# A change to a kernel

A Trainium2 kernel in raw Bass. Each change is traced through the code before it is run; then its result is given, and at the end why.

## The inputs

From the reference program:

~~~python
D_MODEL = 1024
BATCH = 1
SEQ = 1024
DEPTH = 1
PLE_DIM = 256
EPS = 1e-6
HG_HEADS = 4
HG_DK = 128
HG_DV = 128
HG_WIDTH = HG_HEADS * HG_DK
HG_CHUNK = 64
RET_HEADS = 4
RET_DK = 128
RET_DV = 256
RET_QK_WIDTH = RET_HEADS * RET_DK
RET_V_WIDTH = RET_HEADS * RET_DV
RET_CHUNK = 128
ROPE_BASE = 10000.0
IN_SPLITS = [HG_WIDTH, HG_WIDTH, HG_WIDTH, HG_WIDTH,
             RET_QK_WIDTH, RET_QK_WIDTH, RET_V_WIDTH, RET_V_WIDTH,
             D_MODEL, D_MODEL]
IN_TOTAL = sum(IN_SPLITS)
N_GROUPS = 4
EXPERTS_PER_GROUP = 8
N_EXPERTS = N_GROUPS * EXPERTS_PER_GROUP
TOP_K_IN_GROUP = 2
D_EXPERT = 256
kernel_name = 'hybrid_hgrn2_retention_hmoe_block'
_drawn_inputs = setup_inputs
def setup_inputs(seed: int = 0) -> dict:
    key = jax.random.key(seed)
    ks = jax.random.split(key, 24)
    f32 = jnp.float32
    def nrm(k, shape, fan):
        return jax.random.normal(k, shape, f32) * (fan ** -0.5)
    def gain(k, shape):
        return 1.0 + 0.02 * jax.random.normal(k, shape, f32)
    return {
        'x': jax.random.normal(ks[0], (BATCH, SEQ, D_MODEL), f32),
        'p': jax.random.normal(ks[1], (DEPTH, BATCH, SEQ, PLE_DIM), f32),
        'mix_norm': gain(ks[2], (DEPTH, D_MODEL)),
        'w_in': nrm(ks[3], (DEPTH, D_MODEL, IN_TOTAL), D_MODEL),
        'hg_lb_logits': 0.5 * jax.random.normal(ks[4], (DEPTH + 1, HG_WIDTH), f32),
        'hg_norm': gain(ks[5], (DEPTH, HG_DV)),
        'ret_norm': gain(ks[6], (DEPTH, RET_DV)),
        'w_branch_a': nrm(ks[7], (DEPTH, HG_WIDTH, D_MODEL), HG_WIDTH),
        'w_branch_b': nrm(ks[8], (DEPTH, RET_V_WIDTH, D_MODEL), RET_V_WIDTH),
        'w_out': nrm(ks[9], (DEPTH, D_MODEL, D_MODEL), D_MODEL),
        'ffn_norm': gain(ks[10], (DEPTH, D_MODEL)),
        'w_router_group': nrm(ks[11], (DEPTH, D_MODEL, N_GROUPS), D_MODEL),
        'b_router_group': 0.01 * jax.random.normal(ks[12], (DEPTH, N_GROUPS), f32),
        'w_router_expert': nrm(ks[13], (DEPTH, D_MODEL, N_EXPERTS), D_MODEL),
        'b_router_expert': 0.01 * jax.random.normal(ks[14], (DEPTH, N_EXPERTS), f32),
        'w_expert_gate': nrm(ks[15], (DEPTH, N_EXPERTS, D_MODEL, D_EXPERT), D_MODEL),
        'w_expert_up': nrm(ks[16], (DEPTH, N_EXPERTS, D_MODEL, D_EXPERT), D_MODEL),
        'w_expert_down': nrm(ks[17], (DEPTH, N_EXPERTS, D_EXPERT, D_MODEL), D_EXPERT),
        'ple_norm': gain(ks[18], (DEPTH, D_MODEL)),
        'w_ple_gate': nrm(ks[19], (DEPTH, D_MODEL, D_MODEL), D_MODEL),
        'w_ple_proj': nrm(ks[20], (DEPTH, PLE_DIM, D_MODEL), PLE_DIM),
        'final_norm': gain(ks[21], (D_MODEL,)),
    }
def setup_inputs(seed=0):
    import zlib
    import numpy as np
    out = dict(_drawn_inputs(seed))
    spreads = {}
    factors = {'hg_norm': 10.97,
     'ret_norm': 11.892,
     'b_router_group': 6.343,
     'b_router_expert': 14.468,
     'ple_norm': 64.0,
     'final_norm': 7.563,
     'ffn_norm': 3.167}
    for name, (base, spread) in spreads.items():
        noise = np.random.default_rng([zlib.crc32(name.encode()), seed]).standard_normal(out[name].shape)
        drawn = base * np.exp(spread * noise) if base else spread * noise
        out[name] = __import__('jax').numpy.asarray(drawn.astype(out[name].dtype))
    for name, factor in factors.items():
        out[name] = (out[name] * factor).astype(out[name].dtype)
    return out
~~~

## The kernel

This version passes the check below. Parts that the changes do not touch are left out, as marked.

~~~python
from contextlib import ExitStack
import numpy as np
import concourse.bass as bass
import concourse.mybir as mybir
F32 = mybir.dt.float32
F32R = mybir.dt.float32r
I32 = mybir.dt.int32
ALU = mybir.AluOpType
ACT = mybir.ActivationFunctionType
AX = mybir.AxisListType
P = 128
S = 1024
D = 1024
KT = D // P
TT = S // P
HALF = 512
EPS = 1e-6
HG_HEADS, HG_DK, HG_DV = 4, 128, 128
HG_CHUNK = 64
HG_NC = S // HG_CHUNK
RET_HEADS, RET_DK, RET_DV = 4, 128, 256
HG_W = HG_HEADS * HG_DV
RET_QK = RET_HEADS * RET_DK
RET_V = RET_HEADS * RET_DV
VW = HG_W + RET_V
HQ, HF, HI, HGATE = 0, HG_W, 2 * HG_W, 3 * HG_W
RQ = 4 * HG_W
RK = RQ + RET_QK
RV = RK + RET_QK
RGATE = RV + RET_V
GA = RGATE + RET_V
GB = GA + D
# ... lines 33 to 36 left out
DE = 256
PAIRS = 2 * S
OVER = (PAIRS - 1) // P
# ... lines 40 to 44 left out
CHUNKS = 3 * EXPERTS
# ... lines 46 to 50 left out
class Steps:
    def __init__(self, eng, sem, base=0):
        self.eng, self.sem, self.base, self.n = eng, sem, base, 0
    def add(self, ins):
# ... lines 55 to 57 left out
    def wait(self, n=None):
        self.eng.wait_ge(self.sem, self.base + (self.n if n is None else n))
# ... lines 60 to 62 left out
def over(eng, n, body):
    body(0)
    if n > 2:
        with eng.Fori(1, n - 1) as i:
            body(i)
    if n > 1:
        body(n - 1)
def at(i, n):
    return isinstance(i, int) and i == n
def first(i):
    return at(i, 0)
def bc(ap, dim, n):
    a = ap.unsqueeze(dim)
    shape = list(a.shape)
    shape[dim] = n
    return a.to_broadcast(shape)
class Memory:
# ... lines 80 to 85 left out
    def __init__(self, nc, stage):
        self.nc, self.stage, self.ctx = nc, stage, ExitStack()
# ... lines 88 to 91 left out
    def sb(self, name, shape, dt=F32):
        return self.ctx.enter_context(self.nc.sbuf_tensor(f"{self.stage}_{name}", shape, dt))
    def ps(self, name, shape):
        return self.ctx.enter_context(self.nc.psum_tensor(f"{self.stage}_{name}", shape, F32))
    def sem(self, name):
        self.sems.append(self.nc.alloc_semaphore(f"{self.stage}_{name}"))
# ... lines 98 to 193 stand in the diff
        nc.tensor.matmul(out, sh, mh, start=(k == 0), stop=False)
        nc.tensor.matmul(out, sh, ml, start=False, stop=False)
# ... lines 196 to 207 stand in the diff
        return (raw or m.sb(name + "_raw", [P, 2, kt, w]), m.sb(name + "_hi", [P, 2, kt, w], F32R),
                m.sb(name + "_lo", [P, 2, kt, w], F32R))
    def ask(self, sp, blocks, sources, loaded):
        sp.wait_ge(self.lo_ok, blocks)
        for u in range(2):
            sp.dma_start(self.raw[:, u], sources[u]).then_inc(loaded[u], 16)
    def load(self, sp, i, u, src, kt=KT):
        if first(i) and self.asked:
            return
        if not first(i):
            sp.wait_ge(self.lo_ok, 2 * i - 1 + u)
        sp.dma_start(self.raw[:, u, 0:kt], src).then_inc(self.loaded[u], 16)
    def split_hi(self, act, i, u, kt=KT):
        act.wait_ge(self.loaded[u], 16 * i + 16)
        if not first(i):
            act.wait_ge(self.used, self.per * (2 * i - 1 + u))
        self.nc.scalar.copy(self.hi[:, u, 0:kt], self.raw[:, u, 0:kt]).then_inc(self.hi_ok, 1)
    def split_lo(self, dve, i, u, kt=KT):
# ... lines 226 to 314 stand in the diff
    return [w_in[:, :, c:c + P] for c in cols]
def project_block(nc, pe, ring, kept, i, u, sums, per_done, then=None):
    pe.wait_ge(ring.lo_ok, 2 * i + u + 1)
    for half in range(2):
        cols = slice(half * HALF, (half + 1) * HALF)
        mm = three_passes(nc, sums[:, half, :],
                          [(ring.hi[:, u, k, :], ring.lo[:, u, k, :], kept["hT_hi"][:, k, cols],
                            kept["hT_lo"][:, k, cols]) for k in range(KT)])
    mm.then_inc(per_done, 1)
def hgrn_heads(nc, dram, kept):
    NL = len(LEVELS)
    with Memory(nc, "hgrn") as m:
        ga, gb_, gc = m.sb("sig_z", [P, S]), m.sb("sig_minus_z", [P, S]), m.sb("sig_q", [P, S])
        q, k, b = m.sb("q", [P, S]), m.sb("k", [P, S]), m.sb("b", [P, S])
        X = m.sb("scaled", [P, 3, S])
# ... lines 330 to 341 left out
        sums = m.ps("sums", [P, 2, 2, HALF])
        pairs = m.ps("pairs", [P, 2, TT, HG_CHUNK])
        kv = m.ps("kv", [P, 4, P])
        outs = m.ps("outs", [P, 4, HG_DV])
        consts, bound_d, bound, zeroed = m.sem("consts"), m.sem("bound_d"), m.sem("bound"), m.sem("zeroed")
        projected = m.sem("projected")
# ... lines 348 to 350 left out
        paired, masked = m.sem("paired"), m.sem("masked")
        since, tail_sub, tail = m.sem("since"), m.sem("tail_sub"), m.sem("tail")
        q_in_ok, k_out_ok = m.sem("q_in_ok"), m.sem("k_out_ok")
        k_turned, k_tok_ok = m.sem("k_turned"), m.sem("k_tok_ok")
# ... lines 355 to 361 stand in the diff
        block = m.block()
        @block.sync
        def _(sp):
            sp.dma_start(masks[:], dram["hg_masks"]).then_inc(consts, 16)
            sp.dma_start(reset[:], dram["hg_reset"]).then_inc(consts, 16)
            sp.dma_start(logits[:], dram["hg_lb_logits"]).then_inc(consts, 16)
# ... lines 368 to 370 left out
            ring.ask(sp, 2 * HG_HEADS, first_weights(dram, "reten"), kept["asked"]["reten"])
        @block.gpsimd
        def _(pool):
            def head(i):
                if not first(i):
                    pool.wait_ge(out_ok, 2 * i)
                nc.gpsimd.tensor_copy(v[:], values[:, :, bass.ds(i * HG_DV, HG_DV)]).then_inc(v_ok, 1)
# ... lines 378 to 385 stand in the diff
            act.wait_ge(bound, 2)
            def level(i, l):
                act.wait_ge(sub, 2 * NL * i + 2 * l + 2)
                nc.scalar.activation(X[:, l % 3, :], X[:, l % 3, :], ACT.Exp).then_inc(expd, 1)
            def gates(i):
                if not first(i):
# ... lines 392 to 394 left out
                act.wait_ge(projected, 2 * i + 1)
                nc.scalar.activation(ga[:], sums[:, 1].rearrange("p a b -> p (a b)"), ACT.Sigmoid).then_inc(sig, 1)
                nc.scalar.activation(gb_[:], sums[:, 1].rearrange("p a b -> p (a b)"), ACT.Sigmoid,
                                     scale=-1.0).then_inc(sig, 1)
                act.wait_ge(sig, 4 * i + 1)
                nc.scalar.activation(ga[:], ga[:], ACT.Ln, bias=lb[:, 1, bass.ds(i, 1)],
                                     scale=lb[:, 2, bass.ds(i, 1)]).then_inc(sig, 1)
# ... lines 402 to 407 left out
                act.wait_ge(projected, 2 * i + 2)
                nc.scalar.activation(gc[:], sums[:, 0].rearrange("p a b -> p (a b)"), ACT.Sigmoid).then_inc(sig, 1)
            gates(0)
            def head(i):
                def keys(half):
                    act.wait_ge(k_turned, 2 * i + half + 1)
                    nc.scalar.copy(k_tok[:, 4 * half:4 * half + 4, :], kv[:]).then_inc(k_tok_ok, 1)
# ... lines 415 to 426 left out
                for half in range(2):
                    act.wait_ge(out_ok, 2 * i + half + 1)
                    nc.scalar.copy(values[:, 4 * half:4 * half + 4, bass.ds(i * HG_DV, HG_DV)],
                                   outs[:]).then_inc(out_stored, 1)
            over(act, HG_HEADS, head)
        @block.vector
        def _(dve):
# ... lines 434 to 441 stand in the diff
            dve.wait_ge(bound, 2)
            def halves(t, h):
                v = t.rearrange("p (n two h) -> p n two h", two=2, h=h)
                return v[:, :, 0, :], v[:, :, 1, :]
            def exponents(l):
# ... lines 447 to 450 left out
                nc.vector.tensor_tensor(x_upper, upper, ref, ALU.subtract).then_inc(sub, 1)
                nc.vector.tensor_tensor(x_lower, ref, lower, ALU.subtract).then_inc(sub, 1)
            def gated(i):
                dve.wait_ge(sig, 4 * i + 2)
                nc.vector.tensor_scalar(k[:], gb_[:], lb[:, 2, bass.ds(i, 1)], None, ALU.mult).then_inc(qk, 1)
                dve.wait_ge(sig, 4 * i + 3)
                nc.vector.tensor_tensor_scan(b[:], reset[:], ga[:], 0.0, ALU.mult, ALU.add).then_inc(qk, 1)
# ... lines 458 to 461 left out
                nc.vector.tensor_tensor(ga[:].rearrange("p (n c) -> p n c", c=HG_CHUNK),
                                        bv[:, :, HG_CHUNK - 1:HG_CHUNK].to_broadcast([P, HG_NC, HG_CHUNK]), bv,
                                        ALU.subtract).then_inc(tail_sub, 1)
                dve.wait_ge(sig, 4 * i + 4)
                nc.vector.tensor_tensor(q[:], sums[:, 0].rearrange("p a b -> p (a b)"), gc[:], ALU.mult).then_inc(qk, 1)
            gated(0)
            def head(i):
                dve.wait_ge(qk, 3 * i + 3)
                def products(l):
                    h = LEVELS[l]
                    x_lower, x_upper = halves(X[:, l % 3, :], h)
                    dve.wait_ge(expd, NL * i + l + 1)
                    nc.vector.tensor_tensor(x_upper, x_upper, halves(q[:], h)[1], ALU.mult).then_inc(mul, 1)
                    nc.vector.tensor_tensor(x_lower, x_lower, halves(k[:], h)[0], ALU.mult).then_inc(mul, 1)
                def mask(n):
# ... lines 477 to 481 left out
                    nc.vector.copy_predicated(scores[:], bc(masks[:, l, :], 1, TT), pairs[:, n % 2]).then_inc(masked, 1)
                def states(g):
                    dve.wait_ge(kv_ok, 2 * i + g + 1)
                    for c in range(8 * g, min(8 * g + 8, SU)):
                        if c:
                            dve.wait_ge(state_ok, SU * i + c)
                        nc.vector.scalar_tensor_tensor(
                            out=state[:, c + 1, :], in0=state[:, c, :],
                            scalar=ends[:, c:c + 1],
                            in1=(kv, outs)[c % 2][:, (c // 2) % 4, :], op0=ALU.mult, op1=ALU.add).then_inc(state_ok, 1)
# ... lines 492 to 528 left out
        def _(pe):
# ... lines 530 to 539 left out
            def head(i):
                def pair(n):
# ... lines 542 to 618 left out
def retention_heads(nc, dram, kept):
    NC = TT
    with Memory(nc, "reten") as m:
        raw = m.sb("raw", [P, 2, S])
# ... lines 623 to 634 left out
        sums = m.ps("sums", [P, 2, 2, HALF])
        keys_ps = m.ps("keys", [P, 4, P])
        pairs = m.ps("pairs", [P, 4, P])
        kv = m.ps("kv", [P, 2, RET_DV])
        outs = m.ps("outs", [P, 2, RET_DV])
        consts, zeroed = m.sem("consts"), m.sem("zeroed")
        projected, copied, swap_ok = m.sem("projected"), m.sem("copied"), m.sem("swap_ok")
# ... lines 642 to 646 left out
        ring = Ring(nc, m, KT, P, projected, slots=kept["weight_slots"], asked=kept["asked"]["reten"])
        values, ident = kept["values"], kept["ident"]
        w_in = dram["w_in"].rearrange("(k p) c -> p k c", p=P)
        SU = NC - 1
        H = P // 2
        block = m.block()
        @block.sync
        def _(sp):
# ... lines 655 to 669 left out
        def _(pool):
            def head(i):
                if not first(i):
                    pool.wait_ge(out_ok, 4 * i)
                nc.gpsimd.tensor_copy(v[:], values[:, :, bass.ds(HG_W + i * RET_DV, RET_DV)]).then_inc(v_ok, 1)
            over(pool, RET_HEADS, head)
        @block.scalar
        def _(act):
# ... lines 678 to 680 left out
            def head(i):
# ... lines 682 to 691 left out
                def keys(half):
                    act.wait_ge(consts, 16 * 6)
                    act.wait_ge(k_turned, 2 * i + half + 1)
                    nc.scalar.activation(k_tok[:, 4 * half:4 * half + 4, :], keys_ps[:], ACT.Copy,
                                         scale=to_state[:, bass.ds(i, 1)]).then_inc(k_tok_ok, 1)
# ... lines 697 to 810 left out
def gate_heads(nc, dram, kept):
    NJ = VW // P
    HG_PAIRS = HG_W // (2 * P)
    HEADS = HG_HEADS + RET_HEADS
    with Memory(nc, "gate") as m:
        values, y_hi, y_lo, ident = kept["values"], kept["y_hi"], kept["y_lo"], kept["ident"]
        sq = m.sb("sq", [P, VW])
        mean, root, rstd = (m.sb(n, [P, TT, HEADS]) for n in ("mean", "root", "rstd"))
        hg_gain, ret_gain = m.sb("hg_gain", [P, 1]), m.sb("ret_gain", [P, 2])
        scaled = m.sb("scaled", [P, TT, P])
# ... lines 821 to 823 left out
        turned = m.ps("turned", [P, 2, TT, P])
        consts = m.sem("consts")
        squared, reduced = m.sem("squared"), m.sem("reduced")
        means, rooted, rstd_ok = m.sem("means"), m.sem("rooted"), m.sem("rstd_ok")
        projected, scaled_ok, turned_ok = m.sem("projected"), m.sem("scaled_ok"), m.sem("turned_ok")
        silu_ok, y_ok, hi_ok, lo_ok = m.sem("silu_ok"), m.sem("y_ok"), m.sem("hi_ok"), m.sem("lo_ok")
        ring = Ring(nc, m, KT, P, projected, slots=kept["weight_slots"], asked=kept["asked"]["gate"])
        w_in = dram["w_in"].rearrange("(k p) c -> p k c", p=P)
        block = m.block()
# ... lines 833 to 846 left out
            def pair(i):
                for u in range(2):
                    col = HGATE + (2 * i + u) * P if is_hg(i) else RGATE + (2 * i + u - HG_W // P) * P
                    ring.load(sp, i, u, w_in[:, :, bass.ds(col, P)])
# ... lines 851 to 900 left out
            def scale(i, u):
                t = 2 * i + u
                if not (first(i) and u == 0):
                    dve.wait_ge(turned_ok, t)
                head = bass.ds(t, 1) if is_hg(i) else bass.ds(i - HG_PAIRS + HG_HEADS, 1)
                nc.vector.tensor_tensor(scaled[:], values[:, :, bass.ds(t * P, P)],
                                        rstd[:, :, head].to_broadcast([P, TT, P]), ALU.mult).then_inc(scaled_ok, 1)
# ... lines 908 to 947 left out
    def __init__(self, nc, start):
        self.nc, self.start = nc, start
    def at(self, name, kib, shape, dt=F32):
        return self.nc.alloc_sbuf_tensor_at(f"two_{name}", shape, dt, offset=self.start + int(kib * 1024))
    def pair(self, name, kib, shape):
        return self.at(name + "_raw", kib, shape), self.at(name + "_lo", kib, shape, F32R)
class ExpertRing:
    def __init__(self, nc, m, board):
        self.nc = nc
        self.slots = [board.pair(f"chunk{n}", kib, [P, CHUNK]) for n, kib in enumerate(RAW_AT)]
        self.his = [board.at(f"hi{n}", kib, [P, CHUNK], F32R) for n, kib in enumerate(HI_AT)]
        self.landed = [m.sem(f"landed{n}") for n in range(SLOTS)]
        self.hi_ok, self.lo_ok, self.used = m.sem("ring_hi_ok"), m.sem("ring_lo_ok"), m.sem("ring_used")
# ... lines 961 to 976 left out
    def low(self, n):
        return self.slots[n % SLOTS][1]
    def high(self, n):
        return self.his[n % HI_SLOTS]
    def load(self, sp, dram, n):
        if n >= SLOTS:
            sp.wait_ge(self.used, n - SLOTS + 1)
        c = self.chunk_at(n)
        sp.dma_start(self.raw(n)[:], dram["w_e"][c * P:(c + 1) * P, :]).then_inc(self.landed[n % SLOTS], 16)
    def wait_landed(self, eng, n):
        eng.wait_ge(self.landed[n % SLOTS], 16 * (n // SLOTS) + 16)
    def split_hi(self, act, n):
        self.wait_landed(act, n)
        if n >= HI_SLOTS:
            act.wait_ge(self.used, n - HI_SLOTS + 1)
        self.nc.scalar.copy(self.high(n)[:], self.raw(n)[:]).then_inc(self.hi_ok, 1)
    def split_lo(self, dve, n):
        dve.wait_ge(self.hi_ok, n + 1)
        self.nc.vector.tensor_tensor(self.low(n)[:], self.raw(n)[:], self.high(n)[:].bitcast(F32),
                                     ALU.subtract).then_inc(self.lo_ok, 1)
def second_part(nc, dram, kept, out):
    KA, KB = HG_W // P, RET_V // P
    R = GROUPS + EXPERTS
    T, G, E, N = TT, GROUPS, EXPERTS, PER_GROUP
    KD = DE // P
    KP = PLE // P
    last = KT - 1
    with Memory(nc, "two") as m:
        board = Board(nc, kept["start"])
        ident = kept["ident"]
        m.sb("room", [P, int(ROOM * 256)])
        banks = m.ps("banks", [P, 8, HALF])
# ... lines 1009 to 1014 left out
        ring = Ring(nc, m, KT, P, multiplied, per=2, slots=kept["weight_slots"], asked=kept["merge_asked"])
        w_in = dram["w_in"].rearrange("(k p) c -> p k c", p=P)
# ... lines 1017 to 1027 left out
        x_in = [m.sem(f"x_in{t}") for t in range(TT)]
# ... lines 1029 to 1031 left out
        whole = board.at("whole", 72, [P, 2, KT, P])
        rows = board.at("rows", 80, [P, 2, D])
        sq = board.at("sq", 136, [P, D])
        gain_row = board.at("gain_row", 140, [P, D])
# ... lines 1036 to 1039 left out
        either, since = board.at("either", 145.8125, [P, T, E]), board.at("since", 146.8125, [P, T - 1, E])
# ... lines 1041 to 1054 left out
        dst, tok = board.at("dst", 203.78125, [P, E], I32), board.at("tok", 203.90625, [P, E], I32)
# ... lines 1056 to 1064 left out
        stat = board.at("stat", 205.5, [P, 8, T])
        ple_gain = board.at("ple_gain", 205.75, [P, KT])
        consts, late_consts = m.sem("consts"), m.sem("late_consts")
        gained_r = m.sem("gained_r")
        turned_ok, copied, routed = m.sem("turned_ok"), m.sem("copied"), m.sem("routed")
        summed, mean_ok, rooted, rstd_ok = m.sem("summed"), m.sem("mean_ok"), m.sem("rooted"), m.sem("rstd_ok")
# ... lines 1071 to 1079 left out
        hT_hi, hT_lo = board.at("hT2_hi", 42, [P, 2, KD, P], F32R), board.at("hT2_lo", 44, [P, 2, KD, P], F32R)
# ... lines 1081 to 1085 left out
        hT_hi_ok, hT_lo_ok, y_ok = m.sem("hT_hi_ok"), m.sem("hT_lo_ok"), m.sem("y_ok")
# ... lines 1087 to 1111 left out
        rows_in, stored = [m.sem(f"rows_in{u}") for u in range(2)], [m.sem(f"stored{u}") for u in range(2)]
# ... lines 1113 to 1117 left out
        block = m.block()
        def slot(c, n):
            return 2 * c + n // 2, n % 2
        def products(c, n, half):
            return 8 * c + 2 * n + half + 1
# ... lines 1123 to 1194 left out
            def statistics(t):
                dve.wait_ge(summed, 2 * t + 2)
                V.tensor_scalar(stat[:, 2, t:t + 1], stat[:, 0, t:t + 1], stat[:, 1, t:t + 1], EPS,
                                ALU.add, ALU.add).then_inc(mean_ok, 1)
                dve.wait_ge(rooted, t + 1)
                V.reciprocal(stat[:, 4, t:t + 1], stat[:, 3, t:t + 1]).then_inc(rstd_ok, 1)
# ... lines 1201 to 1394 left out
            def low(t):
                dve.wait_ge(t_hi_ok, t + 1)
                V.tensor_tensor(t_lo[:, t % 2].rearrange("p k t -> p (k t)"), banks_at(0, 2),
                                t_hi[:, t % 2].bitcast(F32).rearrange("p k t -> p (k t)"), ALU.subtract).then_inc(t_lo_ok, 1)
# ... lines 1399 to 1441 left out
            def load(c, n):
                i, u = slot(c, n)
                src = [w_in[:, :, bass.ds(GA + c * P, P)], w_in[:, :, bass.ds(GB + c * P, P)],
                       w_a[:, :, bass.ds(c * P, P)], w_b[:, :, bass.ds(c * P, P)]][n]
                ring.load(sp, i, u, src, kts[n])
# ... lines 1447 to 1569 left out
            def square(t, half):
                act.wait_ge(evicted, 8 + t + 1 if half else 4 + t // 2 + 1)
                if t or half:
                    act.wait_ge(summed, 2 * t + half)
                cols = slice(half * HALF, (half + 1) * HALF)
                A.activation(sq[:, cols], x2[:, t, cols], ACT.Square, scale=D ** -0.5,
                             accum_out=stat[:, half, t:t + 1]).then_inc(summed, 1)
            def copy(t, part):
                act.wait_ge(turned_ok, 2 * t + part + 1)
                if t >= 2:
                    act.wait_ge(routed, t - 1)
                A.copy(whole[:, t % 2, 4 * part:4 * part + 4, :], banks[:, part, :].rearrange("p (k t) -> p k t", t=P)
                       ).then_inc(copied, 1)
# ... lines 1583 to 1604 left out
            def store(e):
                act.wait_ge(chunks.used, chunks.place_of(e, 2) + 1)
                if e >= YS:
                    act.wait_ge(scattered[e % YS], 16 * (e // YS))
                for half in range(2):
                    A.copy(y[:, e % YS, half * HALF:(half + 1) * HALF], banks[:, 5 + half, :]).then_inc(y_ok, 1)
# ... lines 1611 to 1665 left out
            def high(t):
                act.wait_ge(turned3, t + 1)
                if t >= 2:
                    act.wait_ge(gate_mm, 2 * t - 2)
                A.copy(t_hi[:, t % 2].rearrange("p k t -> p (k t)"), banks_at(0, 2)).then_inc(t_hi_ok, 1)
# ... lines 1671 to 1757 left out
        def _(pe):
            def tile(c):
# ... lines 1760 to 1769 left out
                for n, (j0, kt) in enumerate(((0, KA), (KA, KB))):
# ... lines 1771 to 1774 left out
                    for half in range(2):
                        sums = banks[:, 4 + 2 * n + half, :].rearrange("p (a b) -> p a b", b=P)
# ... lines 1777 to 1782 left out
            def project(n, t, sums, waits=False):
                for k in range(KT):
# ... lines 1785 to 1788 left out
                    hi, lo = (a[:, k, t * P:(t + 1) * P] for a in (m_hi, m_lo))
# ... lines 1790 to 1806 left out
            def turn(t, part):
# ... lines 1808 to 1840 left out
            def slots(a, b):
# ... lines 1842 to 1870 left out
            def gate_up(u, part, hi, lo):
                sums = banks[:, 2 + u, :]
                for j in range(KT // 2):
                    k = part * KT // 2 + j
                    cols = slice(j * 2 * DE, (j + 1) * 2 * DE)
# ... lines 1876 to 1883 left out
            def down(u, hi, lo):
                for half in range(2):
                    parts = []
                    for k in range(KD):
                        cols = slice(k * D + half * HALF, k * D + (half + 1) * HALF)
# ... lines 1889 to 1906 left out
            for e in range(EXPERTS):
# ... lines 1908 to 1919 left out
                if e:
                    pe.wait_ge(hT_lo_ok, e)
                turn_h(e % 2).then_inc(h_turned, 1)
            last_down(EXPERTS - 1)
            def over_slots():
                pe.wait_ge(over_placed, marks["over"])
# ... lines 1926 to 1930 left out
            def spill(j):
# ... lines 1932 to 1934 left out
                pe.wait_ge(o["w_lo"], 3 * j + 3)
# ... lines 1936 to 1940 left out
                pe.wait_ge(o["hT_lo"], j + 1)
                down(0, chunks.his[2], chunks.low(95)).then_inc(chunks.used, 1)
                pe.wait_ge(o["y"], 2 * j + 2)
            further(pe, over_slots, spill)
            def proj(t):
# ... lines 1946 to 1950 left out
                for half in range(2):
                    cols = slice(half * HALF, (half + 1) * HALF)
# ... lines 1953 to 1963 left out
            def gate_half(t, half):
                u, cols = t % 2, slice(half * HALF, (half + 1) * HALF)
                sums = banks[:, 2 + half, :]
# ... lines 1967 to 1987 left out
def shape_constants():
# ... lines 1989 to 2002 left out
    scale = RET_DK ** -0.5
# ... lines 2004 to 2016 left out
def build(nc, dram, out):
    dram = dict(dram)
    Memory.sems.clear()
# ... lines 2020 to 2022 left out
    with Memory(nc, "kept") as top:
        kept = {"ident": top.sb("ident", [P, P])}
        with Memory(nc, "mix") as mix:
            kept["start"] = nc.sbuf_base
            kept["hT_hi"] = mix.sb("hT_hi", [P, KT, S], F32R)
            kept["hT_lo"] = mix.sb("hT_lo", [P, KT, S], F32R)
            kept["weight_slots"] = Ring.slots(mix, KT, P, "w")
            kept["asked"] = {stage: [mix.sem(f"{stage}_asked{u}") for u in range(2)]
                             for stage in ("hgrn", "reten", "gate")}
            kept["merge_asked"] = [nc.alloc_semaphore(f"merge_asked{u}") for u in range(2)]
# ... lines 2033 to 2043 stand in the diff
            kept["y_lo"] = mix.sb("y_lo", [P, VW // P, S], F32R)
            gate_heads(nc, dram, kept)
            Memory.recycle(nc)
            second_part(nc, dram, kept, out)
def layout(x, p, mix_norm, w_in, hg_lb_logits, hg_norm, ret_norm, w_branch_a, w_branch_b, w_out,
           ffn_norm, w_router_group, b_router_group, w_router_expert, b_router_expert,
           w_expert_gate, w_expert_up, w_expert_down, ple_norm, w_ple_gate, w_ple_proj, final_norm):
    def turned(v):
        return np.ascontiguousarray(np.asarray(v).reshape(-1, P).T)
    def chunks(gate, up, down, finals):
        both = np.stack([gate, up], axis=2).reshape(EXPERTS, 2, KT // 2, P, 2 * DE).transpose(0, 1, 3, 2, 4)
        ends = down.reshape(EXPERTS, 1, DE // P, P, D).transpose(0, 1, 3, 2, 4)
        both, ends = both.reshape(EXPERTS, 2, P, CHUNK), ends.reshape(EXPERTS, 1, P, CHUNK)
        finals = [f.reshape(2, P, D).transpose(1, 0, 2).reshape(P, CHUNK) for f in finals]
        return np.concatenate([np.concatenate([both, ends], axis=1).reshape(CHUNKS * P, CHUNK), *finals])
    a = {
        "x": x.reshape(S, D), "w_in": w_in[0],
        "w_a": w_branch_a[0], "w_b": w_branch_b[0], "w_out": w_out[0],
        "w_rg": w_router_group[0], "w_re": w_router_expert[0], "b_rg": b_router_group, "b_re": b_router_expert,
# ... lines 2063 to 2069 stand in the diff
    a.update(shape_constants())
    return {n: np.ascontiguousarray(v) for n, v in a.items()}
def kernel(**inputs):
    from concourse import bacc
    from concourse.bass_utils import run_bass_kernel_spmd
    arrays = layout(**{n: np.asarray(v) for n, v in inputs.items()})
    nc = bacc.Bacc("TRN2", target_bir_lowering=False, num_devices=1)
    dram = {n: nc.dram_tensor(n, a.shape, mybir.dt.from_np(a.dtype), kind="ExternalInput").ap()
            for n, a in arrays.items()}
# ... lines 2079 to 2082 left out
~~~

## The check

Each version is built for the chip and then run in the instruction-level simulator with its race detector on. The run must end, and the outputs must be finite and agree with the reference within bounds. A version can fail by a data race, a semaphore race, a deadlock, NaN or inf, wrong values, a read of memory that it has not written, or a refusal by the build. The simulator fills memory that was never written with NaN and refuses most reads of bytes that still belong to an earlier tile.

## Change 1, to the kernel above

~~~diff
--- before.py
+++ after.py
@@ -98,96 +98,6 @@
         return self.sems[-1]
     def block(self):
         return self.ctx.enter_context(self.nc.Block())
-def normalise_input(nc, dram, kept):
-    with Memory(nc, "norm") as m:
-        xt = m.sb("xt", [P, TT, D])
-        sq = m.sb("sq", [P, D])
-        stat = m.sb("stat", [P, 4, TT])
-        gain = m.sb("gain", [P, KT])
-        whole = m.sb("whole", [P, 2, KT, P])
-        turned = m.ps("turned", [P, 2, KT, P])
-        loaded = [m.sem(f"loaded{t}") for t in range(TT)]
-        consts = m.sem("consts")
-        summed, mean, rooted, rstd = m.sem("summed"), m.sem("mean"), m.sem("rooted"), m.sem("rstd")
-        scaled, turned_ok, gained = m.sem("scaled"), m.sem("turned_ok"), m.sem("gained")
-        hi_ok, lo_ok = m.sem("hi_ok"), m.sem("lo_ok")
-        block = m.block()
-        @block.sync
-        def _(sp):
-            for t in range(TT):
-                sp.dma_start(xt[:, t, :], dram["x"][t * P:(t + 1) * P, :]).then_inc(loaded[t], 16)
-            sp.dma_start(gain[:], dram["mix_norm"]).then_inc(consts, 16)
-            sp.dma_start(kept["ident"][:], dram["ident"]).then_inc(consts, 16)
-            for u in range(2):
-                src = dram["w_in"].rearrange("(k p) c -> p k c", p=P)[:, :, HI + u * 256:HI + (u + 1) * 256]
-                sp.dma_start(kept["value_raw"][:, u], src).then_inc(kept["value_asked"][u], 16)
-        @block.scalar
-        def _(act):
-            def statistics(part):
-                tiles = range(part * TT // 2, (part + 1) * TT // 2)
-                for t in tiles:
-                    act.wait_ge(loaded[t], 16)
-                    if t:
-                        act.wait_ge(summed, t)
-                    nc.scalar.activation(sq[:], xt[:, t, :], ACT.Square,
-                                         accum_out=stat[:, 0, t:t + 1]).then_inc(summed, 1)
-                act.wait_ge(mean, part + 1)
-                nc.scalar.activation(stat[:, 2, tiles[0]:tiles[-1] + 1], stat[:, 1, tiles[0]:tiles[-1] + 1],
-                                     ACT.Sqrt).then_inc(rooted, 1)
-                act.wait_ge(rstd, part + 1)
-            def hi(t, u):
-                act.wait_ge(gained, t + 1)
-                nc.scalar.copy(kept["hT_hi"][:, :, bass.ds(t * P, P)], whole[:, u, :, :]).then_inc(hi_ok, 1)
-            for t in range(TT):
-                if t % (TT // 2) == 0:
-                    statistics(t // (TT // 2))
-                nc.scalar.activation(xt[:, t, :], xt[:, t, :], ACT.Copy, scale=stat[:, 3, t:t + 1]).then_inc(scaled, 1)
-                if t >= 1:
-                    hi(t - 1, (t - 1) % 2)
-            hi(TT - 1, (TT - 1) % 2)
-        @block.tensor
-        def _(pe):
-            pe.wait_ge(consts, 32)
-            def pair(i):
-                for u in range(2):
-                    t = 2 * i + u
-                    pe.wait_ge(scaled, t + 1)
-                    if not first(i):
-                        pe.wait_ge(gained, t - 1)
-                    for k in range(KT):
-                        mm = nc.tensor.transpose(turned[:, u, k, :], xt[:, t, k * P:(k + 1) * P], kept["ident"][:])
-                    mm.then_inc(turned_ok, 1)
-            for i in range(TT // 2):
-                pair(i)
-        @block.vector
-        def _(dve):
-            def statistics(part):
-                tiles = slice(part * TT // 2, (part + 1) * TT // 2)
-                dve.wait_ge(summed, (part + 1) * TT // 2)
-                nc.vector.tensor_scalar(stat[:, 1, tiles], stat[:, 0, tiles], 1.0 / D, EPS,
-                                        ALU.mult, ALU.add).then_inc(mean, 1)
-                dve.wait_ge(rooted, part + 1)
-                nc.vector.reciprocal(stat[:, 3, tiles], stat[:, 2, tiles]).then_inc(rstd, 1)
-            statistics(0)
-            dve.wait_ge(consts, 32)
-            def scale(t, u):
-                dve.wait_ge(turned_ok, t + 1)
-                if t >= 2:
-                    dve.wait_ge(lo_ok, t - 1)
-                nc.vector.tensor_tensor(whole[:, u, :, :], turned[:, u, :, :], bc(gain[:], 2, P),
-                                        ALU.mult).then_inc(gained, 1)
-            def lo(t, u):
-                dve.wait_ge(hi_ok, t + 1)
-                nc.vector.tensor_tensor(kept["hT_lo"][:, :, t * P:(t + 1) * P], whole[:, u, :, :],
-                                        kept["hT_hi"][:, :, t * P:(t + 1) * P].bitcast(F32),
-                                        ALU.subtract).then_inc(lo_ok, 1)
-            scale(0, 0)
-            for t in range(TT):
-                if t == 2:
-                    statistics(1)
-                if t + 1 < TT:
-                    scale(t + 1, (t + 1) % 2)
-                lo(t, t % 2)
 def three_passes(nc, out, parts):
     n = len(parts)
     for k, (sh, sl, mh, ml) in enumerate(parts):
@@ -196,12 +106,12 @@
         mm = nc.tensor.matmul(out, sl, mh, start=False, stop=(k == n - 1))
     return mm
 class Ring:
-    def __init__(self, nc, m, kt, w, used, per=1, name="w", slots=None, asked=None):
+    def __init__(self, nc, m, kt, w, used, per=1, name="w", slots=None, asked=None, split=None):
         self.nc = nc
         self.raw, self.hi, self.lo = slots or Ring.slots(m, kt, w, name)
         self.asked = asked is not None
         self.loaded = asked or [m.sem(f"{name}_loaded{u}") for u in range(2)]
-        self.hi_ok, self.lo_ok = m.sem(name + "_hi_ok"), m.sem(name + "_lo_ok")
+        self.hi_ok, self.lo_ok = split or (m.sem(name + "_hi_ok"), m.sem(name + "_lo_ok"))
         self.used, self.per = used, per
     @staticmethod
     def slots(m, kt, w, name, raw=None):
@@ -226,89 +136,204 @@
         dve.wait_ge(self.hi_ok, 2 * i + u + 1)
         self.nc.vector.tensor_tensor(self.lo[:, u, 0:kt], self.raw[:, u, 0:kt],
                                      self.hi[:, u, 0:kt].bitcast(F32), ALU.subtract).then_inc(self.lo_ok, 1)
-def tokens_out(nc, m, src_hi, src_lo, w_dram, runs, store, act_banks, also=None, slots=None, asked=None):
-    W = 256
-    BANKS = TT // 2
-    sums = m.ps("sums", [P, 2, BANKS, 2, W])
-    full = m.sem("full")
-    stored = {True: m.sem("stored_act"), False: m.sem("stored_dve")}
-    dve_banks = [b for b in range(BANKS) if b not in act_banks]
-    ring = Ring(nc, m, KT, W, full, BANKS, slots=slots, asked=asked)
-    pairs = sum(n for n, _ in runs)
-    w_dram = w_dram.rearrange("(k p) c -> p k c", p=P)
-    block = m.block()
-    @block.sync
-    def _(sp):
-        done = 0
-        for n, col in runs:
-            if done == 0:
-                def pair(i, col=col):
-                    for u in range(2):
-                        ring.load(sp, i, u, w_dram[:, :, bass.ds(col + (2 * i + u) * W, W)])
-                    if also is not None and first(i):
-                        also[0](sp)
-                over(sp, n, pair)
-            else:
-                with sp.Fori(done, done + n) as i:
-                    for u in range(2):
-                        ring.load(sp, i, u, w_dram[:, :, bass.ds(col + (2 * (i - done) + u) * W, W)])
-            done += n
-    def drain(eng, i, u, banks, mine):
-        for b in banks:
-            eng.wait_ge(full, (2 * i + u) * BANKS + b + 1)
-            store(eng, b, (2 * i + u) * W, sums[:, u, b]).then_inc(stored[mine], 1)
-    @block.scalar
-    def _(act):
-        ring.split_hi(act, 0, 0)
-        def pair(i):
-            ring.split_hi(act, i, 1)
-            drain(act, i, 0, act_banks, True)
-            if not at(i, pairs - 1):
-                ring.split_hi(act, i + 1, 0)
-            drain(act, i, 1, act_banks, True)
-        over(act, pairs, pair)
-    @block.vector
-    def _(dve):
-        ring.split_lo(dve, 0, 0)
-        def pair(i):
-            ring.split_lo(dve, i, 1)
-            if also is not None and also[2] and first(i):
-                dve.wait_ge(also[1], also[2])
-            drain(dve, i, 0, dve_banks, False)
-            if not at(i, pairs - 1):
-                ring.split_lo(dve, i + 1, 0)
-            drain(dve, i, 1, dve_banks, False)
-        over(dve, pairs, pair)
-    @block.tensor
-    def _(pe):
-        def pair(i):
+def normalised_values(nc, dram, kept):
+    W, BLOCKS, QUARTERS = 512, (HI, RV, RV + 512), 4
+    KQ = KT // QUARTERS
+    with Memory(nc, "vals") as m:
+        values, hT_hi, hT_lo, ident = kept["values"], kept["hT_hi"], kept["hT_lo"], kept["ident"]
+        ring_raw, ring_hi, ring_lo = kept["weight_slots"]
+        w_hi = m.sb("w_hi", [P, 2, KT, W], F32R)
+        start = nc.sbuf_base
+        w_raw = m.sb("w_raw", [P, 2, KT, W])
+        w_lo = nc.alloc_sbuf_tensor_at("vals_w_lo", [P, 2, KT, W], F32R, offset=start)
+        gain_row = m.sb("gain_row", [P, D])
+        stat = m.sb("stat", [P, 4, TT])
+        turned = m.ps("turned", [P, 2, KT, P])
+        sums = m.ps("sums", [P, 4, W])
+        x_in = [m.sem(f"x_in{t}") for t in range(TT)]
+        w_in = [m.sem(f"w_in{n}") for n in range(QUARTERS)]
+        consts = m.sem("consts")
+        summed, mean_ok, rooted, rstd_ok = m.sem("summed"), m.sem("mean_ok"), m.sem("rooted"), m.sem("rstd_ok")
+        scaled, turned_ok, hT_hi_ok, hT_lo_ok = m.sem("scaled"), m.sem("turned_ok"), m.sem("hT_hi_ok"), m.sem("hT_lo_ok")
+        w_hi_ok, w_lo_ok, full = m.sem("w_hi_ok"), m.sem("w_lo_ok"), m.sem("full")
+        stored = [m.sem("stored_act"), m.sem("stored_dve")]
+        block = m.block()
+        def x(t):
+            return values[:, t, HG_W:VW]
+        def quarter(n):
+            return slice(n * KQ, (n + 1) * KQ)
+        def group(b, t):
+            return b * TT + t
+        def store_before(eng, g):
+            if g >= 4:
+                eng.wait_ge(stored[g % 2], (g - 4) // 2 + 1)
+        @block.sync
+        def _(sp):
+            def load_x(t):
+                sp.dma_start(x(t), dram["x"][t * P:(t + 1) * P, :]).then_inc(x_in[t], 16)
+            def load_w(b, n):
+                if b:
+                    sp.wait_ge(w_hi_ok, 4 * (b - 1) + n + 1)
+                src = dram["w_in"].rearrange("(k p) c -> p k c", p=P)[:, quarter(n), BLOCKS[b]:BLOCKS[b] + W]
+                sp.dma_start(w_raw[:, b % 2, quarter(n), :], src).then_inc(w_in[n], 16)
+            load_x(0)
+            sp.dma_start(gain_row[:], dram["mix_norm_row"].to_broadcast([P, D])).then_inc(consts, 16)
+            sp.dma_start(ident[:], dram["ident"]).then_inc(consts, 16)
+            load_w(0, 0)
+            load_x(1)
+            for n in range(1, QUARTERS):
+                load_w(0, n)
+            for t in range(2, TT):
+                load_x(t)
+            for n in range(QUARTERS):
+                load_w(1, n)
+            sp.wait_ge(summed, TT)
+            for u, src in enumerate(first_weights(dram, "hgrn")):
+                sp.dma_start(ring_raw[:, u], src).then_inc(kept["asked"]["hgrn"][u], 16)
+            sp.wait_ge(full, TT)
+            for n in range(QUARTERS):
+                load_w(2, n)
+        @block.scalar
+        def _(act):
+            def weights(b, n):
+                act.wait_ge(w_in[n], 16 * (b + 1))
+                if b == 2:
+                    act.wait_ge(full, TT)
+                nc.scalar.copy(w_hi[:, b % 2, quarter(n), :], w_raw[:, b % 2, quarter(n), :]).then_inc(w_hi_ok, 1)
+            def square(t):
+                act.wait_ge(x_in[t], 16)
+                if t:
+                    act.wait_ge(summed, t)
+                nc.scalar.activation(ring_raw[:, 0].rearrange("p k c -> p (k c)"), x(t), ACT.Square,
+                                     accum_out=stat[:, 0, t:t + 1]).then_inc(summed, 1)
+            def root(t):
+                act.wait_ge(mean_ok, t + 1)
+                nc.scalar.activation(stat[:, 2, t:t + 1], stat[:, 1, t:t + 1], ACT.Sqrt).then_inc(rooted, 1)
+            def high(t):
+                for half in range(2):
+                    act.wait_ge(turned_ok, 2 * t + half + 1)
+                    ks = slice(4 * half, 4 * half + 4)
+                    nc.scalar.copy(hT_hi[:, ks, t * P:(t + 1) * P], turned[:, t % 2, ks, :]).then_inc(hT_hi_ok, 1)
+            def store(b, t):
+                act.wait_ge(full, group(b, t) + 1)
+                col = b * W
+                nc.scalar.copy(values[:, t, col:col + W], sums[:, group(b, t) % 4, :]).then_inc(stored[0], 1)
+            square(0)
+            root(0)
+            weights(0, 0)
+            high(0)
+            weights(0, 1)
+            square(1)
+            root(1)
+            weights(0, 2)
+            weights(0, 3)
+            high(1)
+            for t in range(TT):
+                if t + 2 < TT:
+                    square(t + 2)
+                    root(t + 2)
+                    high(t + 2)
+                if t >= 4:
+                    weights(1, t - 4)
+                if t % 2 == 0:
+                    store(0, t)
+            act.wait_ge(summed, TT)
             for u in range(2):
-                pe.wait_ge(ring.lo_ok, 2 * i + u + 1)
-                for tt in range(TT):
-                    b = tt // 2
-                    if not first(i) and tt % 2 == 0:
-                        mine = b in act_banks
-                        banks = act_banks if mine else dve_banks
-                        pe.wait_ge(stored[mine], (2 * i - 2 + u) * len(banks) + banks.index(b) + 1)
-                    mm = three_passes(nc, sums[:, u, b, tt % 2, :],
-                                      [(src_hi[:, k, tt * P:(tt + 1) * P], src_lo[:, k, tt * P:(tt + 1) * P],
-                                        ring.hi[:, u, k, :], ring.lo[:, u, k, :]) for k in range(KT)])
-                    if tt % 2 == 1:
-                        mm.then_inc(full, 1)
-        over(pe, pairs, pair)
-def project_values(nc, dram, kept):
-    with Memory(nc, "vals") as m:
-        values = kept["values"]
-        def store(eng, b, col, psum):
-            dst = values[:, 2 * b:2 * b + 2, bass.ds(col, 256)]
-            if eng.engine == nc.scalar.engine:
-                return nc.scalar.copy(dst, psum)
-            return nc.vector.tensor_copy(dst, psum)
-        def ask(sp):
-            for u, src in enumerate(first_weights(dram, "hgrn")):
-                sp.dma_start(kept["weight_slots"][0][:, u], src).then_inc(kept["asked"]["hgrn"][u], 16)
-        tokens_out(nc, m, kept["hT_hi"], kept["hT_lo"], dram["w_in"], [(1, HI), (2, RV)], store, [0, 2], (ask, None, 0),
-                   Ring.slots(m, KT, 256, "w", kept["value_raw"]), kept["value_asked"])
+                act.wait_ge(kept["asked"]["hgrn"][u], 16)
+                nc.scalar.copy(ring_hi[:, u], ring_raw[:, u]).then_inc(kept["hgrn_split"][0], 1)
+            for t in range(0, TT, 2):
+                store(1, t)
+                weights(2, t // 2)
+            for t in range(0, TT, 2):
+                store(2, t)
+        @block.vector
+        def _(dve):
+            def weights(b, n):
+                dve.wait_ge(w_hi_ok, 4 * b + n + 1)
+                raw = w_raw[:, b % 2, quarter(n), :]
+                nc.vector.tensor_tensor(w_lo[:, b % 2, quarter(n), :], raw, w_hi[:, b % 2, quarter(n), :].bitcast(F32),
+                                        ALU.subtract).then_inc(w_lo_ok, 1)
+            def scale(t):
+                dve.wait_ge(summed, t + 1)
+                nc.vector.tensor_scalar(stat[:, 1, t:t + 1], stat[:, 0, t:t + 1], 1.0 / D, EPS,
+                                        ALU.mult, ALU.add).then_inc(mean_ok, 1)
+                dve.wait_ge(rooted, t + 1)
+                nc.vector.reciprocal(stat[:, 3, t:t + 1], stat[:, 2, t:t + 1]).then_inc(rstd_ok, 1)
+                dve.wait_ge(rstd_ok, t + 1)
+                for half in range(2):
+                    cols = slice(half * HALF, (half + 1) * HALF)
+                    nc.vector.scalar_tensor_tensor(out=x(t)[:, cols], in0=x(t)[:, cols], scalar=stat[:, 3, t:t + 1],
+                                                   in1=gain_row[:, cols], op0=ALU.mult, op1=ALU.mult).then_inc(scaled, 1)
+            def low(t):
+                for half in range(2):
+                    dve.wait_ge(hT_hi_ok, 2 * t + half + 1)
+                    ks = slice(4 * half, 4 * half + 4)
+                    nc.vector.tensor_tensor(hT_lo[:, ks, t * P:(t + 1) * P], turned[:, t % 2, ks, :],
+                                            hT_hi[:, ks, t * P:(t + 1) * P].bitcast(F32), ALU.subtract).then_inc(hT_lo_ok, 1)
+            def store(b, t):
+                dve.wait_ge(full, group(b, t) + 1)
+                col = b * W
+                nc.vector.tensor_copy(values[:, t, col:col + W], sums[:, group(b, t) % 4, :]).then_inc(stored[1], 1)
+            dve.wait_ge(consts, 32)
+            scale(0)
+            weights(0, 0)
+            low(0)
+            weights(0, 1)
+            scale(1)
+            weights(0, 2)
+            weights(0, 3)
+            low(1)
+            for t in range(TT):
+                if t + 2 < TT:
+                    scale(t + 2)
+                    low(t + 2)
+                if t >= 4:
+                    weights(1, t - 4)
+                if t % 2:
+                    store(0, t)
+            for u in range(2):
+                dve.wait_ge(kept["hgrn_split"][0], u + 1)
+                nc.vector.tensor_tensor(ring_lo[:, u], ring_raw[:, u], ring_hi[:, u].bitcast(F32),
+                                        ALU.subtract).then_inc(kept["hgrn_split"][1], 1)
+            for t in range(1, TT, 2):
+                weights(2, t // 2)
+                store(1, t)
+            for t in range(1, TT, 2):
+                store(2, t)
+        @block.tensor
+        def _(pe):
+            def turn(t):
+                for half in range(2):
+                    pe.wait_ge(scaled, 2 * t + half + 1)
+                    if t >= 2:
+                        pe.wait_ge(hT_lo_ok, 2 * (t - 2) + half + 1)
+                    for k in range(4 * half, 4 * half + 4):
+                        mm = nc.tensor.transpose(turned[:, t % 2, k, :], x(t)[:, k * P:(k + 1) * P], ident[:])
+                    mm.then_inc(turned_ok, 1)
+            def products(b, t):
+                g = group(b, t)
+                store_before(pe, g)
+                for k in range(KT):
+                    if k % 4 == 0 and b == 0:
+                        pe.wait_ge(hT_lo_ok, 2 * t + k // 4 + 1)
+                    if k % KQ == 0 and t == 0:
+                        pe.wait_ge(w_lo_ok, 4 * b + k // KQ + 1)
+                    sh, sl = hT_hi[:, k, t * P:(t + 1) * P], hT_lo[:, k, t * P:(t + 1) * P]
+                    wh, wl = w_hi[:, b % 2, k, :], w_lo[:, b % 2, k, :]
+                    nc.tensor.matmul(sums[:, g % 4, :], sh, wh, start=(k == 0), stop=False)
+                    nc.tensor.matmul(sums[:, g % 4, :], sh, wl, start=False, stop=False)
+                    mm = nc.tensor.matmul(sums[:, g % 4, :], sl, wh, start=False, stop=(k == KT - 1))
+                mm.then_inc(full, 1)
+            pe.wait_ge(consts, 32)
+            turn(0)
+            turn(1)
+            for t in range(TT):
+                products(0, t)
+                if t + 2 < TT:
+                    turn(t + 2)
+            for b in (1, 2):
+                for t in range(TT):
+                    products(b, t)
 def first_weights(dram, stage):
     w_in = dram["w_in"].rearrange("(k p) c -> p k c", p=P)
     cols = {"hgrn": (HF, HQ), "reten": (RQ, RK), "gate": (HGATE, HGATE + P), "merge": (GA, GB)}[stage]
@@ -355,7 +380,8 @@
         kv_ok, state_ok = m.sem("kv_ok"), m.sem("state_ok")
         out_ok, out_stored = m.sem("out_ok"), m.sem("out_stored")
         v_ok, ends_ok = m.sem("v_ok"), m.sem("ends_ok")
-        ring = Ring(nc, m, KT, P, projected, slots=kept["weight_slots"], asked=kept["asked"]["hgrn"])
+        ring = Ring(nc, m, KT, P, projected, slots=kept["weight_slots"], asked=kept["asked"]["hgrn"],
+                    split=kept["hgrn_split"])
         values, ident = kept["values"], kept["ident"]
         w_in = dram["w_in"].rearrange("(k p) c -> p k c", p=P)
         SU = 15
@@ -378,8 +404,6 @@
             over(pool, HG_HEADS, head)
         @block.scalar
         def _(act):
-            ring.split_hi(act, 0, 0)
-            ring.split_hi(act, 0, 1)
             act.wait_ge(bound_d, 1)
             nc.scalar.activation(lb[:, 1, :], lb[:, 0, :], ACT.Sigmoid).then_inc(bound, 1)
             nc.scalar.activation(lb[:, 2, :], lb[:, 0, :], ACT.Sigmoid, scale=-1.0).then_inc(bound, 1)
@@ -434,8 +458,6 @@
             nc.vector.memset(scores[:], 0.0).then_inc(zeroed, 1)
             nc.vector.memset(state[:, 0, :], 0.0).then_inc(zeroed, 1)
             nc.vector.memset(lb[:, 3, :], 0.0).then_inc(zeroed, 1)
-            ring.split_lo(dve, 0, 0)
-            ring.split_lo(dve, 0, 1)
             dve.wait_ge(consts, 48)
             nc.vector.tensor_tensor(lb[:, 0, :], logits[:, 0, :], logits[:, 1, :], ALU.subtract).then_inc(bound_d, 1)
             dve.wait_ge(zeroed, 3)
@@ -2033,11 +2055,8 @@
             kept["asked"]["merge"] = kept["merge_asked"]
             with Memory(nc, "heads") as heads:
                 kept["values"] = heads.sb("values", [P, TT, VW])
-                with Memory(nc, "first") as early:
-                    kept["value_raw"] = early.sb("raw", [P, 2, KT, 256])
-                    kept["value_asked"] = [early.sem(f"asked{u}") for u in range(2)]
-                    normalise_input(nc, dram, kept)
-                    project_values(nc, dram, kept)
+                kept["hgrn_split"] = [mix.sem("hgrn_split_hi"), mix.sem("hgrn_split_lo")]
+                normalised_values(nc, dram, kept)
                 hgrn_heads(nc, dram, kept)
                 retention_heads(nc, dram, kept)
             kept["y_hi"] = mix.sb("y_hi", [P, TT, VW], F32R)
@@ -2063,7 +2082,7 @@
         "w_e": chunks(w_expert_gate[0], w_expert_up[0], w_expert_down[0],
                       [w_ple_proj[0], p.reshape(S, PLE).T] + [w_ple_gate[0][2 * P * n:2 * P * (n + 1)] for n in range(KT // 2)]),
         "final_norm": final_norm.reshape(1, D), "ffn_norm": ffn_norm.reshape(1, D), "ffn_norm_col": turned(ffn_norm),
-        "mix_norm": turned(mix_norm), "ple_norm": turned(ple_norm),
+        "mix_norm_row": mix_norm.reshape(1, D), "ple_norm": turned(ple_norm),
         "hg_norm": turned(hg_norm), "ret_norm": turned(ret_norm),
         "hg_lb_logits": hg_lb_logits.reshape(2, HG_HEADS, P).transpose(2, 0, 1),
     }
~~~

### Trace

1. The diff, hunk by hunk.
 - `normalise_input` is removed, with its PSUM `turned`, `xt`, `whole` and semaphores.
 - `Ring` gains `split=`, which supplies `hi_ok, lo_ok`.
 - `tokens_out` and `project_values` give way to `normalised_values`. It touches `w_hi`, `w_raw`, `w_lo` placed at `start`, `gain_row`, `stat`, PSUM `turned` and `sums`, 26 semaphores, and x kept in `values[:, t, HG_W:VW]`.
 - `hgrn_heads` passes `split=kept["hgrn_split"]` and loses its two `split_hi(act, 0, ..)` and two `split_lo(dve, 0, ..)` calls.
 - `build` drops `value_raw` and `value_asked` and adds two `mix` semaphores.
 - `layout` replaces `mix_norm` by `mix_norm_row`, shape [1, 1024].

2. Space. Bytes per partition live in `vals`: ident 512, hT_hi and hT_lo 65536, weight slots 3 x 8192 = 24576, values 8 x 1536 x 4 = 49152, w_hi 32768, w_raw 32768, gain_row 4096, stat 128. The sum is 209536, or 204.6 KiB. The Trainium skill's SBUF page gives about 208 KiB usable (212992 bytes), and `board.at("ple_gain", 205.75, ...)` in the base already reaches further. PSUM: `turned` is 2 x 8 x 128 x 4 = 8 KiB and `sums` is 8 KiB, exactly eight banks. Semaphores: 26 replace 18 + 5 + 2, and the two `hgrn_split` replace the two that hgrn's Ring made. Space closes.

3. Is `w_lo` over `w_raw` a clash? `start = nc.sbuf_base` is read just before `w_raw` is allocated, so both cover the same 32 KiB. DVE's `weights` computes raw minus hi into the same elements, one element to one element with equal size. An exact overlay has no shifted overlap. ACT reads raw first, and DVE waits `w_hi_ok, 4 * b + n + 1`. `Board.pair` overlays raw and lo in the same way with the same call. PE reads the bytes under `w_lo`, which DVE wrote under that name.

4. Reuse of weight slot 0. Block 2 loads wait `full, TT`, then `w_hi_ok >= 4 + n + 1`. `full` = 8 means all block 0 matmuls completed; they in turn waited `w_lo_ok` 1 to 4, so DVE has finished with raw slot 0 too. ACT's `weights(2, n)` waits `w_in[n] >= 48` and `full >= 8` before writing `w_hi[:, 0]`. Block 1 uses slot 1, which is fresh.

5. Can two DMAs share `w_in[n]` in flight? Load (1, n) waits `w_hi_ok >= n + 1`, signalled by the ACT copy that already waited `w_in[n] >= 16`. Load (2, n) waits `4 + n + 1`, after the copy that waited 32. One DMA per semaphore is in flight at a time. `consts` collects two DMAs and is only waited at the full 32.

6. x in `values`. DMA writes columns 512..1535 of tile t; `square(t)` waits `x_in[t]`; DVE scales in place after `summed, t + 1` and after `rstd_ok, t + 1`, so the same-engine scalar read that the VectorE page warns about has its wait. PE transposes after `scaled, 2 * t + half + 1`. Store (1, t) overwrites columns 512..1023 only after `full >= 9 + t`; the last transposes precede those matmuls on PE, which completes in program order. Store (0, t) writes 0..511, which x does not use. The destinations HI, RV, RV+512 land at 0, 512, 1024, which hgrn and retention (`HG_W + i * RET_DV`) read.

7. `turned` slots. Half 0 and half 1 of a slot are separate banks. `turn(t)` for t = 2 waits `hT_lo_ok` 1, then 2: DVE's read of that half is over, and it followed ACT's read through `hT_hi_ok`. For t = 7 it waits 11 and 12, tile 5's counts. ACT moves on to half 1 while DVE reads half 0, a different bank. `low` has one PSUM input only.

8. `sums` banks. g = b * 8 + t uses bank g % 4; even g is stored by ACT, odd by DVE. At g = 4 PE waits `stored[0] >= 1`, g = 5 `stored[1] >= 1`, g = 12 `stored[0] >= 5`, which is store (1, 0); g = 23 waits `stored[1] >= 10`, which is g = 19. Each matches the fourth previous group, so PE never writes a bank being read. Groups open with `start=(k == 0)` in their own bank.

9. Could the four queues block each other? Prologue: ACT square 0, DVE mean, ACT root, DVE scale 0, PE turn 0, ACT `high(0)`, DVE `low(0)`, then tile 1 likewise. PE issues `turn(1)` before products, so `high(1)` does not wait on the weights. In the loop at t = 0, `high(2)` needs `turn(2)`, issued after products (0, 0), which needs `hT_lo_ok` 2 and `w_lo_ok` 4, both ready before the loop.

10. Middle and end. At t = 4, `high(6)` needs products (0, 4), which needs store (0, 0), already issued at t = 0. At t = 5, `high(7)` needs products (0, 5) and so store (0, 1), issued by DVE at t = 1. `weights(1, 0)` needs SP's load, free since `w_hi_ok` 1. After the loop ACT waits the hgrn weights; SP has only `summed` 8 left before asking them. Then products (1, 4) needs store (1, 0), ACT's next instruction. DVE's `weights(2, 0)` needs `w_hi_ok` 9, which ACT gives after store (1, 0) once SP has seen `full` 8. No cycle forms.

11. The scratch `ring_raw[:, 0]` takes 1024 squares per partition, which is KT x P. Each square waits `summed, t`, and SP loads hgrn weights over it only after `summed, TT`. The accumulated columns of `stat` are distinct, and each reader waits on its writer.

12. The handover to hgrn. `hgrn_split[0]` and `[1]` each stand at 2 when hgrn starts. `project_block` for i = 0 waits `lo_ok` 1 and 2, met by real splits of the same slots; the HF, HQ order is `first_weights`. For i = 1, `load` waits `lo_ok` 1 and 2, `split_hi` waits `loaded[u]` 32, and `split_lo` waits `hi_ok` 3 and 4. The removed calls have exactly these effects, and `load` still returns at i = 0 because `asked` is given. The asked DMA is waited by ACT in `vals`.

13. Operands and constants. `mix_norm_row` broadcasts over partitions in a DRAM source, and a DMA source may repeat. `gain_row` and `ident` are waited by DVE and PE through `consts` 32. `scalar_tensor_tensor` takes SBUF inputs all starting at partition 0. Matmuls are F32R, 128 stationary columns by 512 moving, one bank of fp32. Arithmetic remains x * rstd * gain, with the same three-pass split. Whether a left-out line still names `mix_norm` cannot be seen; the only printed use is removed.

14. Weighing. No fault emerges. The riskiest access is the block 2 DMA into `w_raw[:, 0]`, the bytes of block 0's `w_lo`; `sp.wait_ge(full, TT)` closes it. The remaining doubt is the fixed-offset allocation outliving its context, for which `Board` is printed evidence. The forecast is a pass.

Verdict before the run: it passes the check (chance of passing: 88 in 100).

### Result

The version passed the check. It also gave the right result on a Trainium2 chip.

## Why change 1 passed

A near version failed with a semaphore race:

~~~text
SemaphoreRace: Activation (I-86) waits for semaphore $118 vals_w_in0 >= 16, which can be met by SP (I-56) (incremented it to 16) and also by SP (I-67) (incremented it to 32): on hardware the wait may pass after either.
~~~

From that version to this one:

~~~diff
--- before.py
+++ after.py
@@ -173,4 +173,6 @@
                 sp.dma_start(x(t), dram["x"][t * P:(t + 1) * P, :]).then_inc(x_in[t], 16)
             def load_w(b, n):
+                if b:
+                    sp.wait_ge(w_hi_ok, 4 * (b - 1) + n + 1)
                 src = dram["w_in"].rearrange("(k p) c -> p k c", p=P)[:, quarter(n), BLOCKS[b]:BLOCKS[b] + W]
                 sp.dma_start(w_raw[:, b % 2, quarter(n), :], src).then_inc(w_in[n], 16)
~~~

The place most easily broken is `w_in[n]`, one semaphore for three DMAs: blocks 0, 1 and 2 of quarter n. Block 1 goes to `w_raw` slot 1, which nothing yet occupies, so no memory hazard holds its load back; only the semaphore needs the order.

Within `load_w`, `sp.wait_ge(w_hi_ok, 4 * (b - 1) + n + 1)` gives it. ACT's copies run in the order n = 0 to 3 within each block, so `w_hi_ok` reaches n + 1 only after the copy that waited `w_in[n] >= 16`. For block 2 the value 4 + n + 1 follows the copy that waited 32. The load after that waits behind it, so each count has one source.

The near version lacked exactly that wait. Its message shows ACT's `vals_w_in0 >= 16` being met by SP I-56 (to 16) or by I-67 (to 32); likely these are quarter 0 of blocks 0 and 1. The deciding rule is in the message and in the Trainium skill's DMA page: two DMAs in flight must not share a semaphore when a wait counts only the first, because a later DMA's early engine increments can fill the count before the first has landed. The near version on a chip: not run.

The trace in hindsight. The forecast was right, and step 5 decided it: it asked whether two DMAs can share `w_in[n]` in flight and closed that with the wait which the near version lacks. Step 14 ranks the block 2 load as riskiest, closed by `sp.wait_ge(full, TT)`; that is a separate memory reuse. One sentence of step 9 is too strong: on ACT `high(1)` stands behind `weights(0, 0)` to `weights(0, 3)`, so it does wait for block 0's weights to land; issuing `turn(1)` first on PE only keeps it clear of the waits in `products`. That adds no cycle. Step 13 left open whether an unprinted line still names `mix_norm`, and step 14 left open the fixed-offset allocation; the pass in the simulator and the right result on the chip settle both for this version. Step 3's reliance on `Board` was supporting evidence, beside its own exact-overlay argument.

To carry over. When a change loads successive blocks through one DMA semaphore, check, for each wait that counts only the earlier DMAs, that the later DMA is issued after that wait or after the increments it counts, even where the blocks go to different buffers.
